# A change to a kernel

A Trainium2 kernel in raw Bass. Each change is traced through the code before it is run; then its result is given, and at the end why.

## The inputs

From the reference program:

~~~python
D_MODEL = 1024
BATCH = 1
SEQ = 512
DEPTH = 1
EPS = 1e-6
SGU_CHUNK = 128
SGU_GROUPS = 8
SGU_WIDTH = D_MODEL
SGU_GROUP_DIM = SGU_WIDTH // SGU_GROUPS
GLA_HEADS = 4
GLA_DK = D_MODEL // 2
GLA_DV = D_MODEL
GLA_HEAD_DK = GLA_DK // GLA_HEADS
GLA_HEAD_DV = GLA_DV // GLA_HEADS
GLA_LOWRANK = 16
GLA_GATE_NORMALIZER = 16.0
GLA_CHUNK = 64
D_FF = -(-(8 * D_MODEL) // (3 * 256)) * 256
IN_SIZES = (SGU_WIDTH, SGU_WIDTH, GLA_DK, GLA_DK, GLA_DV, GLA_DV, GLA_LOWRANK, D_MODEL, D_MODEL)
IN_COLS = 2 * SGU_WIDTH + 2 * GLA_DK + 2 * GLA_DV + GLA_LOWRANK + 2 * D_MODEL
kernel_name = "hybrid_gmlp_gla_gated_merge"
_drawn_inputs = setup_inputs
def setup_inputs(seed: int = 0) -> dict:
    key = jax.random.key(seed)
    ks = jax.random.split(key, 24)
    L = DEPTH
    nrm = jax.random.normal
    def dense(k, fan_in, fan_out):
        return nrm(k, (L, fan_in, fan_out), jnp.float32) * fan_in ** -0.5
    def gain(k, d):
        return 1.0 + 0.05 * nrm(k, (L, d), jnp.float32)
    return {
        "x": nrm(ks[0], (BATCH, SEQ, D_MODEL), jnp.float32),
        "norm1_w": gain(ks[1], D_MODEL),
        "w_in": dense(ks[2], D_MODEL, IN_COLS),
        "b_in": 0.02 * nrm(ks[3], (L, IN_COLS), jnp.float32),
        "sgu_ln_w": gain(ks[4], SGU_WIDTH),
        "sgu_ln_b": 0.02 * nrm(ks[5], (L, SGU_WIDTH), jnp.float32),
        "sgu_w": 0.5 * SGU_CHUNK ** -0.5 * nrm(ks[6], (L, SGU_GROUPS, SGU_CHUNK, SGU_CHUNK), jnp.float32),
        "sgu_b": 1.0 + 0.1 * nrm(ks[7], (L, SGU_GROUPS, SGU_CHUNK), jnp.float32),
        "w_gk2": dense(ks[8], GLA_LOWRANK, GLA_DK),
        "b_gk": 0.1 * nrm(ks[9], (L, GLA_DK), jnp.float32),
        "gla_norm_w": gain(ks[10], GLA_HEAD_DV),
        "w_branch_a": dense(ks[11], SGU_WIDTH, D_MODEL),
        "w_branch_b": dense(ks[12], GLA_DV, D_MODEL),
        "w_out": dense(ks[13], D_MODEL, D_MODEL),
        "norm2_w": gain(ks[14], D_MODEL),
        "w_ffn_gate": dense(ks[15], D_MODEL, D_FF),
        "w_ffn_up": dense(ks[16], D_MODEL, D_FF),
        "w_ffn_down": dense(ks[17], D_FF, D_MODEL),
        "final_norm_w": 1.0 + 0.05 * nrm(ks[18], (D_MODEL,), jnp.float32),
    }
def setup_inputs(seed=0):
    import zlib
    import numpy as np
    out = dict(_drawn_inputs(seed))
    spreads = {}
    factors = {'b_in': 3.514,
     'sgu_ln_w': 8.0,
     'sgu_ln_b': 38.011,
     'b_gk': 4.032,
     'gla_norm_w': 3.379,
     'sgu_b': 2.785,
     'norm2_w': 2.834}
    for name, (base, spread) in spreads.items():
        noise = np.random.default_rng([zlib.crc32(name.encode()), seed]).standard_normal(out[name].shape)
        drawn = base * np.exp(spread * noise) if base else spread * noise
        out[name] = __import__('jax').numpy.asarray(drawn.astype(out[name].dtype))
    for name, factor in factors.items():
        out[name] = (out[name] * factor).astype(out[name].dtype)
    return out
~~~

## The kernel

This version passes the check below. Parts that the changes do not touch are left out, as marked.

~~~python
from contextlib import ExitStack
import numpy as np
import concourse.bass as bass
from concourse import mybir
ALU = mybir.AluOpType
ACT = mybir.ActivationFunctionType
F32 = mybir.dt.float32
F32R = mybir.dt.float32r
BF16 = mybir.dt.bfloat16
U8 = mybir.dt.uint8
P = 128
SEQ = 512
D = 1024
TT = SEQ // P
KD = D // P
HEADS = 4
DK = 128
DV = 256
CHUNK = 64
NCH = SEQ // CHUNK
GROUPS = 8
LOWRANK = 16
DFF = 2816
KF = DFF // P
EPS = 1e-6
GATE_NORM = 16.0
KV_BANKS = (2, 3, 5)
BLK = 2048
HALF = 512
C_U, C_V, C_Q, C_K, C_VG, C_R, C_LR, C_GA, C_GB = 0, 1024, 2048, 2560, 3072, 4096, 5120, 5136, 6160
B_VG = 0
B_QK = 8
B_RU = 12
B_MERGE = 20
B_OUT = 36
B_FFN = 40
FFN_IT = DFF // 256
PAIRS = FFN_IT - 1
HT = SEQ // 2
DOWN_BLKS = KF // 2
B_DOWN = B_FFN + 2
N_BLKS = B_DOWN + DOWN_BLKS
SKIPPED = 2 * PAIRS
K_QK, K_LR, K_R, K_U, K_GA, K_GB, K_BGK, K_GN, K_N1, K_N2, K_END = 0, 8, 9, 17, 25, 33, 41, 45, 47, 55, 63
WARM_UP = 17
KB = 1024
BASE = 16512
def build(nc, x, x_t, wstream, w_lr, cols, vbias, lnw, lnb, sgub, sgu_wt, w_gk2, ident_d, causal_d, finalw, out):
    with ExitStack() as ctx:
        def sb(name, kb, shape, dtype=F32):
            return nc.alloc_sbuf_tensor_at(name, shape, dtype, offset=BASE + int(kb * KB))
        def sem(name):
            return ctx.enter_context(nc.semaphore(name))
        def at(p, k, o=0):
            i, c = p
            return c * k + o if i is None else i * (2 * k) + (c * k + o)
# ... lines 57 to 73 left out
        fw = sb("fw", 108, [P, D])
        p1 = sb("p1", 108, [P, 2 * HT])
        u2 = sb("u2", 110, [P, 2 * HT])
        u3 = sb("u3", 205, [P, 2 * HT])
        xn_in = sb("xn_in", 112, [P, TT, D])
        vbias_bc = sb("vbias_bc", 128, [P, 2, D])
        lnw_bc = sb("lnw_bc", 136, [P, D])
        lnb_bc = sb("lnb_bc", 140, [P, D])
        ya = sb("ya", 112, [P, KD, SEQ])
        yb = sb("yb", 128, [P, KD, SEQ])
        mg_hi = sb("mg_hi", 112, [P, KD, SEQ], F32R)
        mg_lo = sb("mg_lo", 128, [P, KD, SEQ], F32R)
        act = sb("act", 112, [P, KF, SEQ])
        qk = sb("qk", 144, [P, 2 * HEADS, SEQ])
        yb_hi = sb("yb_hi", 144, [P, KD, SEQ], F32R)
        yb_lo = sb("yb_lo", 160, [P, KD, SEQ], F32R)
        hx = sb("hx", 140, [P, KD, SEQ])
        tf = [sb(f"tf{n}", 124 + 4 * n, [P, 4, HT]) for n in range(4)]
        tb_hi = [sb(f"tb_hi{n}", 156 + 8 * n, [P, 4, HT], F32R) for n in range(3)]
        tb_lo = [sb(f"tb_lo{n}", 160 + 8 * n, [P, 4, HT], F32R) for n in range(3)]
        wp = [sb(f"wp{c}", 16 * c, [P, 2, KD, 2 * P]) for c in range(2)]
        SLOT = {"A11": 181, "S1": 189, "A22": 189, "S2": 197, "S4": 197, "S3": 32, "A12": 40}
        op_hi = {n: sb(f"{n}_hi", kb, [P, 2, 4, P], F32R) for n, kb in SLOT.items()}
        op_lo = {n: sb(f"{n}_lo", kb + 4, [P, 2, 4, P], F32R) for n, kb in SLOT.items()}
        sq_junk0 = sb("sq_junk0", 190, [P, D])
        sq_junk = sb("sq_junk", 160, [P, D])
        sq_junk2 = sb("sq_junk2", 176, [P, D])
        g = sb("g", 160, [P, HEADS, SEQ])
        cum = sb("cum", 168, [P, NCH, CHUNK])
        rest = sb("rest", 170, [P, NCH, CHUNK])
        expb = sb("expb", 172, [P, NCH, CHUNK])
        ah = [sb(f"ah{s}", 156 + 4 * s, [P, 2, SEQ], F32R) for s in range(2)]
        al = [sb(f"al{s}", 164 + 4 * s, [P, 2, SEQ], F32R) for s in range(2)]
        ken = sb("ken", 176, [P, TT, P])
        osq = sb("osq", 176, [P, SEQ])
        sct = sb("sct", 178, [P, TT, P])
        vst = sb("vst", 180, [P, TT, DV])
        vns = sb("vns", 184, [P, TT, DV])
        state = sb("state", 188, [P, TT - 1, DV])
        kx = sb("kx", 191, [P, TT, CHUNK])
        rs = sb("rs", 195, [P, SEQ])
        lr_raw = sb("lr_raw", 180, [P, KD, P])
        lr_w = sb("lr_w", 184, [P, KD, P], F32R)
        glr = sb("glr", 192, [P, SEQ], F32R)
        gk2_raw = sb("gk2_raw", 188, [P, HEADS * DK])
        gk2 = sb("gk2", 195, [P, HEADS * DK], F32R)
        zabs = sb("zabs", 180, [P, HEADS, SEQ])
        sg_a = sb("sg_a", 176, [P, 2, SEQ])
        sg_b = sb("sg_b", 180, [P, 2, SEQ])
        prod_a = sb("prod_a", 184, [P, 2, SEQ])
        prod_b = sb("prod_b", 188, [P, 2, SEQ])
        sil = sb("sil", 104, [P, 2, SEQ])
# ... lines 126 to 133 left out
        ms, sd, rstd = small[:, 0:4], small[:, 4:8], small[:, 8:12]
# ... lines 135 to 143 left out
        acc = ctx.enter_context(nc.psum_tensor("acc", [P, 8, HALF], F32))
        bank = [acc[:, b, :] for b in range(8)]
# ... lines 146 to 154 left out
        h_landed, fw_landed, lr_landed = sem("h_landed"), sem("fw_landed"), sem("lr_landed")
# ... lines 156 to 162 left out
        sq_sum, sd_ready, rstd_ready, norm_ready = sem("sq_sum"), sem("sd_ready"), sem("rstd_ready"), sem("norm_ready")
# ... lines 164 to 167 left out
        acc_done, acc_free = sem("acc_done"), sem("acc_free")
# ... lines 169 to 171 left out
        vgelu_ready, bn_ready, bnag_ready, vsd_ready, vrstd_ready, vnorm_ready, vscaled, vn_ready = (
            sem("vgelu_ready"), sem("bn_ready"), sem("bnag_ready"), sem("vsd_ready"), sem("vrstd_ready"),
            sem("vnorm_ready"), sem("vscaled"), sem("vn_ready"))
        cum_ready, rest_ready, exp_ready, decayed = sem("cum_ready"), sem("rest_ready"), sem("exp_ready"), sem("decayed")
        staged, kend_turned, ken_ready = sem("staged"), sem("kend_turned"), sem("ken_ready")
        scores_done, sct_ready, kv_done, state_ready = sem("scores_done"), sem("sct_ready"), sem("kv_done"), sem("state_ready")
        mixed_done, mixed_biased, ya_ready = sem("mixed_done"), sem("mixed_biased"), sem("ya_ready")
        o_done, sq_ready, osq_ready, ms_done, osd_ready, orstd_ready, yb_scaled, yb_ready = (
            sem("o_done"), sem("sq_ready"), sem("osq_ready"), sem("ms_done"), sem("osd_ready"),
            sem("orstd_ready"), sem("yb_scaled"), sem("yb_ready"))
        y_hi_ready = sem("y_hi_ready")
        branch_done, branch_free, prod_ready, msum_ready, mg_hi_ready = (
            sem("branch_done"), sem("branch_free"), sem("prod_ready"), sem("msum_ready"), sem("mg_hi_ready"))
        gate_done, up_done, sil_ready, act_ready = sem("gate_done"), sem("up_done"), sem("sil_ready"), sem("act_ready")
        ah_ready, al_ready = sem("ah_ready"), sem("al_ready")
        k1_landed = [sem(f"k1_landed{c}") for c in range(2)]
        k2_landed = [sem(f"k2_landed{c}") for c in range(2)]
        a21_copied = sem("a21_copied")
        s_formed, op_high, s_low, plain_low = sem("s_formed"), sem("op_high"), sem("s_low"), sem("plain_low")
        t_formed, t_high, t_low = sem("t_formed"), sem("t_high"), sem("t_low")
        product_done, taken, joined = sem("product_done"), sem("taken"), sem("joined")
        silp_ready, pair_ready = sem("silp_ready"), sem("pair_ready")
        first_ms_ready = sem("first_ms_ready")
        h0_low = sem("h0_low")
        y_ready, y_stored = sem("y_ready"), sem("y_stored")
        block = ctx.enter_context(nc.Block())
        def wk(t, s):
            return t[s][:, :].rearrange("p (k n) -> p k n", k=KD)
        def wn(t, s):
            return t[s][:, :].rearrange("p (k n) -> p k n", k=2)
        @block.sync
        def _(sp):
            sp.dma_start(xw[:, 0:2, :], x_t[:, 0:2, :]).then_inc(xt_landed[0], 16)
            sp.dma_start(raw[0][:, 0:D], wstream[0][:, 0:D]).then_inc(first_half_landed, 16)
            sp.dma_start(raw[0][:, D:BLK], wstream[0][:, D:BLK]).then_inc(raw_landed[0], 16)
            sp.dma_start(xw[:, 2:4, :], x_t[:, 2:4, :]).then_inc(xt_landed[1], 16)
            sp.dma_start(raw[1][:, :], wstream[1]).then_inc(raw_landed[1], 16)
            for q in range(2, 4):
                sp.dma_start(xw[:, 2 * q:2 * q + 2, :], x_t[:, 2 * q:2 * q + 2, :]).then_inc(xt_landed[q], 16)
            sp.dma_start(swt[:, :, :], sgu_wt).then_inc(swt_landed, 16)
            for t in range(2):
                sp.dma_start(xn_in[:, t, :], x[t * P:(t + 1) * P, :]).then_inc(x_landed[t], 16)
            sp.wait_ge(block0_low, 1)
            with sp.Fori(1, B_DOWN // 2) as i:
                for s in range(2):
                    sp.wait_ge(hi_ready, i * 2 + (s - 1))
                    sp.wait_ge(lo_ready, i * 2 + (s - 1))
                    sp.dma_start(raw[s][:, :], wstream[bass.ds(i * 2 + s, 1)].rearrange("a p n -> (a p) n")
                                 ).then_inc(raw_landed[s], 16)
            def pair_weights(src, c):
                for hf, landed in enumerate((k1_landed[c], k2_landed[c])):
                    ks = slice(4 * hf, 4 * hf + 4)
                    sp.dma_start(wp[c][:, :, ks, :], src.rearrange("a p (k n) -> p a k n", k=KD)[:, :, ks, :]
                                 ).then_inc(landed, 16)
            def pair_read(p):
                sp.wait_ge(op_high, at(p, 7))
                sp.wait_ge(plain_low, at(p, 3))
                sp.wait_ge(s_formed, at(p, 4))
            sp.wait_ge(hi_ready, B_DOWN)
            sp.wait_ge(lo_ready, B_DOWN)
            pair_weights(wstream[B_DOWN:B_DOWN + 2], 0)
            sp.wait_ge(up_done, 2)
            pair_weights(wstream[B_DOWN + 2:B_DOWN + 4], 1)
            with sp.Fori(1, PAIRS // 2) as i:
                for c in range(2):
                    pair_read((i, c - 1))
                    pair_weights(wstream[bass.ds(i * 4 + (B_DOWN + 2 * c), 2)], c)
            pair_read((None, PAIRS - 1))
            for s in range(2):
                sp.dma_start(raw[s][:, :], wstream[B_DOWN + SKIPPED + s]).then_inc(raw_landed[s], 16)
            with sp.Fori(B_DOWN // 2 + 1, N_BLKS // 2) as i:
                for s in range(2):
                    sp.wait_ge(hi_ready, i * 2 + (s - 1))
                    sp.wait_ge(lo_ready, i * 2 + (s - 1))
                    sp.dma_start(raw[s][:, :], wstream[bass.ds(i * 2 + (SKIPPED + s), 1)].rearrange("a p n -> (a p) n")
                                 ).then_inc(raw_landed[s], 16)
            sp.wait_ge(hi_ready, N_BLKS - 2)
            sp.wait_ge(lo_ready, N_BLKS - 2)
            sp.dma_start(raw[0][:, :], wstream[N_BLKS + SKIPPED - 1]).then_inc(raw_landed[0], 16)
            for t in range(TT - 1):
                sp.wait_ge(y_ready, 2 * t + 2)
                sp.dma_start(out[t * P:(t + 1) * P, :], h[:, t, :]).then_inc(y_stored, 16)
            for hf in range(2):
                sp.wait_ge(y_ready, 2 * TT - 1 + hf)
                hs = slice(hf * HALF, (hf + 1) * HALF)
                sp.dma_start(out[(TT - 1) * P:TT * P, hs], h[:, TT - 1, hs]).then_inc(y_stored, 16)
            sp.wait_ge(y_stored, 16 * (TT + 1))
        @block.gpsimd
        def _(pool):
            def low(b, s, landed):
                pool.wait_ge(raw_landed[s], landed)
                pool.wait_ge(hi_ready, b + 1)
                pool.tensor_tensor(w_lo[s][:, :], raw[s][:, :], w_hi[s][:, :], ALU.subtract).then_inc(lo_ready, 1)
            pool.wait_ge(raw_landed[0], 16)
            pool.wait_ge(hi_ready, 1)
            pool.tensor_tensor(w_lo[0][:, D:BLK], raw[0][:, D:BLK], w_hi[0][:, D:BLK], ALU.subtract).then_inc(lo_ready, 1)
            low(1, 1, 16)
            pool.wait_ge(swt_landed, 16)
            pool.affine_select(out=swt[:, :, :], in_=swt[:, :, :], compare_op=ALU.is_ge, fill=0.0, base=0,
                               pattern=[[0, GROUPS], [1, P]], channel_multiplier=-1).then_inc(swt_masked, 1)
            with pool.Fori(1, B_FFN // 2) as i:
                for s in range(2):
                    low(i * 2 + s, s, i * 16 + 16)
            low(B_FFN, 0, 8 * B_FFN + 16)
            for hf in range(2):
                pool.wait_ge(xt_hi_ready, 4 + hf + 1)
                pool.tensor_tensor(xt_lo[:, 4 * hf:4 * hf + 4, 0:P], hx[:, 4 * hf:4 * hf + 4, 0:P],
                                   xt_hi[:, 4 * hf:4 * hf + 4, 0:P], ALU.subtract).then_inc(h0_low, 1)
            low(B_FFN + 1, 1, 8 * B_FFN + 16)
            def plain(name, c, ks, cs, high):
                pool.wait_ge(op_high, high)
                pool.tensor_tensor(op_lo[name][:, :, :, :], wp[c][:, :, ks, cs], op_hi[name][:, :, :, :], ALU.subtract
                                   ).then_inc(plain_low, 1)
            def a11_low(c, high):
                plain("A11", c, slice(0, 4), slice(0, P), high)
            def a12_low(c, high):
                plain("A12", c, slice(4, 8), slice(0, P), high)
            def a22_low(c, high):
                plain("A22", c, slice(4, 8), slice(P, 2 * P), high)
            def gated_pair(p):
                pool.wait_ge(silp_ready, at(p, 1))
                pool.tensor_tensor(act[:, bass.ds(at(p, 2), 2), :].rearrange("p a (h t) -> p (a h) t", h=2),
                                   silp[:, :, :], cq[:, :, 1, :], ALU.mult).then_inc(pair_ready, 1)
            def pair(p, c, first=False, last=False):
                a12_low(c, at(p, 7, (5 if first else 4) - 7))
                if not first:
                    gated_pair((p[0], p[1] - 1))
                a22_low(c, at(p, 7, 6 - 7))
                if not last:
                    a11_low(1 - c, at(p, 7, 1))
            a11_low(0, 1)
            pair((None, 1), 0, first=True)
            with pool.Fori(1, PAIRS // 2) as i:
                for c in (1, 0):
                    pair((i, 1 - c), c)
            pair((None, PAIRS), 1, last=True)
            pool.wait_ge(product_done, 7 * PAIRS - 3)
            low(B_DOWN, 0, 8 * B_DOWN + 16)
            gated_pair((None, PAIRS))
            low(B_DOWN + 1, 1, 8 * B_DOWN + 16)
            with pool.Fori(B_DOWN // 2 + 1, N_BLKS // 2) as i:
                for s in range(2):
                    low(i * 2 + s, s, i * 16 + 16)
            low(N_BLKS - 1, 0, 16 * (N_BLKS // 2 + 1))
        @block.scalar
        def _(a):
            a.dma_start(par[:, :], cols).then_inc(par_landed, 16)
            a.dma_start(ident[:, :], ident_d).then_inc(ident_landed, 16)
            def high(b, s, landed):
                a.wait_ge(raw_landed[s], landed)
                a.activation(w_hi[s][:, :], raw[s][:, :], ACT.Copy).then_inc(hi_ready, 1)
            def high2(b, s, used, n):
                a.wait_ge(used, n)
                high(b, s, (b - s) * 8 + 16)
            def stats(src, t, junk, n0):
                a.activation(junk[:, :], src, ACT.Square, accum_out=ms[:, t:t + 1]).then_inc(sq_sum, 1)
                a.wait_ge(sq_sum, n0 + t + 1)
                a.activation(sd[:, t:t + 1], ms[:, t:t + 1], ACT.Sqrt, bias=eps, scale=1.0 / D).then_inc(sd_ready, 1)
            def split_turned(t):
                for hf in range(2):
                    a.wait_ge(turned_w, 2 * t + hf + 1)
                    ks, ts = slice(4 * hf, 4 * hf + 4), slice(t * P, (t + 1) * P)
                    a.activation(xt_hi[:, ks, ts], hx[:, ks, ts], ACT.Copy).then_inc(xt_hi_ready, 1)
            def x_high(q):
                a.wait_ge(weighed, 2 * q + 2)
                a.activation(xw_hi[:, 2 * q:2 * q + 2, :], xw[:, 2 * q:2 * q + 2, :], ACT.Copy).then_inc(xw_hi_ready, 1)
            x_high(0)
            a.wait_ge(first_half_landed, 16)
            a.activation(w_hi[0][:, 0:D], raw[0][:, 0:D], ACT.Copy).then_inc(first_half_hi, 1)
            a.wait_ge(raw_landed[0], 16)
            a.activation(w_hi[0][:, D:BLK], raw[0][:, D:BLK], ACT.Copy).then_inc(hi_ready, 1)
            x_high(1)
            high(1, 1, 16)
# ... lines 345 to 364 left out
            a.wait_ge(row_done, 1)
            a.activation(rms_row[:, :], bank[0][:, :], ACT.Copy).then_inc(row_ready, 1)
            for q in range(4):
                a.wait_ge(xw_scaled, 2 * q + 2)
                a.activation(xt_hi[:, 2 * q:2 * q + 2, :], xw[:, 2 * q:2 * q + 2, :], ACT.Copy).then_inc(xt_hi_ready, 1)
            a.wait_ge(lr_landed, 16)
            a.activation(lr_w[:, :, :], lr_raw[:, :, :], ACT.Copy).then_inc(lr_hi_ready, 1)
            a.wait_ge(gk2_landed, 16)
            a.activation(gk2[:, :], gk2_raw[:, :], ACT.Copy).then_inc(gk2_hi_ready, 1)
            for j in range(3):
                high2(6 + j, j % 2, block_used, 3 + j + 1)
            high2(9, 1, acc_done, 16)
            for t in range(TT):
                a.wait_ge(acc_free, 8 + 8 + 2 * t + 2)
                a.activation(vgs[:, 1, t, :], vgs[:, 1, t, :], ACT.Gelu_apprx_tanh).then_inc(vgelu_ready, 1)
            a.wait_ge(lr_done, 1)
            a.activation(glr[:, :], bank[4][:, :], ACT.Identity, bias=par[:, K_LR:K_LR + 1]).then_inc(glr_hi_ready, 1)
            def queries_or_keys(i):
                for j in range(2):
                    for t in range(2):
                        n = 2 * j + t
                        a.wait_ge(tile_done, i * 4 + (n + 1))
                        a.activation(qk[:, i * 4 + n, :], bank[n][:, :], ACT.Identity,
                                     bias=par[:, i * 4 + (K_QK + n):i * 4 + (K_QK + n) + 1]).then_inc(tile_free, 1)
                    high2(i * 2 + (B_QK + 2 + j), j, tile_done, i * 4 + (2 * j + 2))
# ... lines 390 to 394 left out
            a.wait_ge(zabs_ready, HEADS)
            a.activation(zabs[:, :, :], zabs[:, :, :], ACT.Exp, scale=-1.0).then_inc(zexp_ready, 1)
            a.wait_ge(zexp_ready, 1)
            a.activation(zabs[:, :, :], zabs[:, :, :], ACT.Ln, bias=1.0).then_inc(zln_ready, 1)
# ... lines 399 to 401 left out
            with a.Fori(0, HEADS) as i:
                def silu_r(t):
                    a.wait_ge(tile_done, i * 4 + (8 + t + 1))
                    a.activation(yb[:, bass.ds(i * 2 + t, 1), :], bank[t][:, :].unsqueeze(1), ACT.Silu,
                                 bias=par[:, bass.ds(i * 2 + (K_R + t), 1)]).then_inc(tile_free, 1)
                silu_r(0)
                a.wait_ge(cum_ready, i + 1)
                a.activation(expb[:, :, :], cum[:, :, :], ACT.Exp, scale=1.0 / GATE_NORM).then_inc(exp_ready, 1)
                a.wait_ge(rest_ready, i + 1)
                a.activation(rest[:, :, :], rest[:, :, :], ACT.Exp, scale=1.0 / GATE_NORM).then_inc(exp_ready, 1)
                a.activation(cum[:, :, :], cum[:, :, :], ACT.Exp, scale=-1.0 / GATE_NORM).then_inc(exp_ready, 1)
                a.wait_ge(vn_ready, 2 * TT)
                a.activation(vst[:, :, :], vgs[:, 0, :, bass.ds(i * DV, DV)], ACT.Copy).then_inc(staged, 1)
                a.activation(vns[:, :, :], vgs[:, 1, :, bass.ds(i * DV, DV)], ACT.Copy).then_inc(staged, 1)
                silu_r(1)
                high2(i * 2 + (B_RU + 2), 0, tile_done, i * 4 + 10)
# ... lines 418 to 420 left out
                a.wait_ge(kend_turned, i + 1)
                a.activation(ken[:, :, :], bank[4][:, :], ACT.Copy).then_inc(ken_ready, 1)
                a.wait_ge(tile_done, i * 4 + 12)
                a.activation(ya[:, bass.ds(i * 2 + 1, 1), :], bank[1][:, :].unsqueeze(1), ACT.Gelu_apprx_tanh,
# ... lines 425 to 434 left out
            for q in range(2):
                a.activation(ya_hi[:, 4 * q:4 * q + 4, :], ya[:, 4 * q:4 * q + 4, :], ACT.Copy).then_inc(y_hi_ready, 1)
            for q in range(2):
                a.wait_ge(yb_ready, 4 * q + 4)
                a.activation(yb_hi[:, 4 * q:4 * q + 4, :], yb[:, 4 * q:4 * q + 4, :], ACT.Copy).then_inc(y_hi_ready, 1)
            with a.Fori(0, KD // 2) as i:
                for j, (sg, kc) in enumerate(((sg_a, K_GA), (sg_b, K_GB))):
# ... lines 442 to 457 left out
            def stats_h(t):
                a.wait_ge(acc_free, 24 + 2 * t + 2)
                stats(h[:, t, :], t, sq_junk, TT)
            def normalise_h(t):
                a.wait_ge(rstd_ready, TT + t + 1)
                if t >= 2:
                    a.wait_ge(turned, 2 * (t - 1))
                a.activation(hn[:, t % 2, :], h[:, t, :], ACT.Identity, scale=rstd[:, t:t + 1]).then_inc(norm_ready, 1)
            stats_h(0)
            normalise_h(0)
# ... lines 468 to 478 left out
            def t_split(n, dst):
                a.wait_ge(t_formed, n + 1)
                a.activation(dst, tf[n][:, :, :], ACT.Copy).then_inc(t_high, 1)
            def a21_copy(c, landed):
                a.wait_ge(k1_landed[c], landed)
                a.activation(diff, wp[c][:, :, 0:4, P:2 * P], ACT.Copy).then_inc(a21_copied, 1)
            def plain_high(name, c, ks, cs, landed, n):
                a.wait_ge(landed[c], n)
                a.activation(op_hi[name][:, :, :, :], wp[c][:, :, ks, cs], ACT.Copy).then_inc(op_high, 1)
            def a11_high(c, n):
                plain_high("A11", c, slice(0, 4), slice(0, P), k1_landed, n)
            def a12_high(c, n):
                plain_high("A12", c, slice(4, 8), slice(0, P), k2_landed, n)
            def a22_high(c, n):
                plain_high("A22", c, slice(4, 8), slice(P, 2 * P), k2_landed, n)
            def s_high(name, src, formed):
                a.wait_ge(s_formed, formed)
                a.activation(op_hi[name][:, :, :, :], src, ACT.Copy).then_inc(op_high, 1)
            def gate(t):
                a.wait_ge(gate_done, t + 1)
                a.activation(sil[:, t, :], bank[t][:, :], ACT.Silu).then_inc(sil_ready, 1)
# ... lines 500 to 512 left out
            def pair_silu(p):
                a.wait_ge(joined, at(p, 5))
                a.wait_ge(taken, at(p, 2))
                a.activation(silp[:, :, :], cq[:, :, 0, :], ACT.Silu).then_inc(silp_ready, 1)
            def take_p1(p, first=False):
                a.wait_ge(product_done, at(p, 7, 1 - 7))
                if not first:
                    a.wait_ge(joined, at(p, 5, 1 - 10))
                a.activation(p1[:, :], bank[0][:, :], ACT.Copy).then_inc(taken, 1)
            def take_c11(p, first=False):
                a.wait_ge(product_done, at(p, 7, 5 - 7))
                if not first:
                    a.wait_ge(pair_ready, at(p, 1, -1))
                a.activation(cq[:, 0, :, :], bank[0][:, :].rearrange("p (g t) -> p g t", g=2), ACT.Copy).then_inc(taken, 1)
            def act_high(m, s):
                a.activation(ah[s][:, :, :], act[:, bass.ds(m * 2, 2), :], ACT.Copy).then_inc(ah_ready, 1)
            def pair(p, c, n, nn, first=False, last=False):
                if not first:
# ... lines 531 to 560 left out
            a.wait_ge(act_ready, 2)
            pair((None, PAIRS), 1, 8 * PAIRS, 0, last=True)
            pair_silu((None, PAIRS))
            a.wait_ge(pair_ready, PAIRS)
            a.dma_start(fw[:, :], finalw.partition_broadcast(P)).then_inc(fw_landed, 16)
            high2(B_DOWN + 2, 0, block_used, 9 + 1)
            act_high(2, 0)
            with a.Fori(0, 4) as i:
                for s in range(2):
                    high2(i * 2 + (B_DOWN + 3 + s), 1 - s, block_used, i * 2 + (9 + 2 + s))
                    act_high(i * 2 + (3 + s), 1 - s)
            a.activation(warm[1], eps, ACT.Sqrt)
            for t in range(TT):
                a.wait_ge(acc_free, 32 + 2 * t + 1)
                a.activation(sq_junk2[:, 0:HALF], h[:, t, 0:HALF], ACT.Square, accum_out=ms[:, t:t + 1]).then_inc(sq_sum, 1)
                a.wait_ge(sq_sum, 2 * TT + 2 * t + 1)
                a.activation(first_ms[:, t:t + 1], ms[:, t:t + 1], ACT.Identity, bias=eps, scale=1.0 / D
                             ).then_inc(first_ms_ready, 1)
                a.wait_ge(acc_free, 32 + 2 * t + 2)
                a.activation(sq_junk2[:, HALF:D], h[:, t, HALF:D], ACT.Square, accum_out=second_sum[:, t:t + 1]).then_inc(sq_sum, 1)
                a.wait_ge(sq_sum, 2 * TT + 2 * t + 2)
                a.wait_ge(first_ms_ready, t + 1)
                a.activation(sd[:, t:t + 1], second_sum[:, t:t + 1], ACT.Sqrt, bias=first_ms[:, t:t + 1], scale=1.0 / D
                             ).then_inc(sd_ready, 1)
        @block.vector
        def _(v):
            v.memset(eps, EPS).then_inc(eps_set, 1)
            v.memset(keep[:, :], 1.0).then_inc(keep_set, 1)
            v.memset(ones_dv[:, :], 1.0 / DV).then_inc(ones_set, 1)
            v.wait_ge(keep_set, 1)
            v.memset(keep[:, :].rearrange("p (c t) -> p c t", t=CHUNK)[:, :, 0:1], 0.0).then_inc(keep_set, 1)
            v.wait_ge(par_landed, 16)
            def weigh_turned(t):
                for hf in range(2):
                    n = 2 * t + hf
                    v.wait_ge(turned, n + 1)
                    ks = slice(4 * hf, 4 * hf + 4)
                    w = par[:, K_N2 + 4 * hf:K_N2 + 4 * hf + 4].unsqueeze(2).broadcast_to([P, 4, P])
                    v.tensor_tensor(hx[:, ks, t * P:(t + 1) * P], bank[2 * t + hf][:, :].rearrange("p (k t) -> p k t", k=4), w, ALU.mult
                                    ).then_inc(turned_w, 1)
            def low_turned(t):
                for hf in range(2):
                    v.wait_ge(xt_hi_ready, 4 + 2 * t + hf + 1)
                    ks, ts = slice(4 * hf, 4 * hf + 4), slice(t * P, (t + 1) * P)
                    v.tensor_tensor(xt_lo[:, ks, ts], hx[:, ks, ts], xt_hi[:, ks, ts], ALU.subtract).then_inc(xt_ready, 1)
            for q in range(4):
                v.wait_ge(xt_landed[q], 16)
                for k in (2 * q, 2 * q + 1):
                    v.tensor_scalar(xw[:, k, :], xw[:, k, :], par[:, K_N1 + k:K_N1 + k + 1], None, ALU.mult
# ... lines 610 to 617 left out
            for t in range(TT):
                v.wait_ge(sd_ready, t + 1)
                v.reciprocal(rstd[:, t:t + 1], sd[:, t:t + 1]).then_inc(rstd_ready, 1)
                v.wait_ge(rstd_ready, t + 1)
                v.tensor_scalar(rms_diag[:, t, :], ident[:, :], rstd[:, t:t + 1], float(DV), ALU.mult, ALU.mult
                                ).then_inc(diag_ready, 1)
            v.wait_ge(vbias_landed, 16)
            def values(i):
                for t in range(TT):
                    for hf in range(2):
                        v.wait_ge(acc_done, i * 8 + (2 * t + hf + 1))
                        cs = slice(hf * HALF, (hf + 1) * HALF)
                        v.scalar_tensor_tensor(vgs[:, i, t, cs], bank[2 * t + hf][:, :], rstd[:, t:t + 1],
                                               vbias_bc[:, i, cs], ALU.mult, ALU.add).then_inc(acc_free, 1)
            values(0)
            v.wait_ge(row_ready, 1)
            for k in range(KD):
                v.tensor_tensor(xw[:, k, :], xw[:, k, :], rms_row[:, :], ALU.mult).then_inc(xw_scaled, 1)
            for q in range(4):
                ks = slice(2 * q, 2 * q + 2)
# ... lines 638 to 654 left out
            v.scalar_tensor_tensor(glr[c1, :], bank[4][c1, :], par[c1, K_LR:K_LR + 1], glr[c1, :],
                                   ALU.add, ALU.subtract).then_inc(glr_ready, 1)
            for t in range(TT):
                v.wait_ge(vgelu_ready, t + 1)
                for hf in range(2):
                    v.bn_stats(bnst[:, t, hf, :], vgs[:, 1, t, hf * HALF:(hf + 1) * HALF]).then_inc(bn_ready, 1)
                v.wait_ge(bn_ready, 2 * t + 2)
                v.bn_aggr(bnag[:, t, :], bnst[:, t, :, :]).then_inc(bnag_ready, 1)
            for hd in range(HEADS):
                v.wait_ge(zabs_ready, hd + 1)
                v.tensor_scalar(g[:, hd, :], bank[4 + hd][:, :], par[:, K_BGK + hd:K_BGK + hd + 1], 0.0,
                                ALU.add, ALU.min).then_inc(zmin_ready, 1)
            v.wait_ge(zln_ready, 1)
            v.wait_ge(zmin_ready, HEADS)
            v.tensor_tensor(g[:, :, :], g[:, :, :], zabs[:, :, :], ALU.subtract).then_inc(g_ready, 1)
            v.wait_ge(vsd_ready, 1)
            v.reciprocal(rstd[:, :], sd[:, :]).then_inc(vrstd_ready, 1)
            v.wait_ge(vrstd_ready, 1)
            v.wait_ge(ln_landed, 32)
            for t in range(TT):
                v.tensor_scalar(vgs[:, 1, t, :], vgs[:, 1, t, :], bnag[:, t, 0:1], rstd[:, t:t + 1],
                                ALU.subtract, ALU.mult).then_inc(vnorm_ready, 1)
            for t in range(TT):
                v.wait_ge(vnorm_ready, t + 1)
                v.tensor_tensor(vgs[:, 1, t, :], vgs[:, 1, t, :], lnw_bc[:, :], ALU.mult).then_inc(vscaled, 1)
            for t in range(TT):
                v.wait_ge(vscaled, t + 1)
                v.tensor_tensor(vgs[:, 1, t, :], vgs[:, 1, t, :], lnb_bc[:, :], ALU.add).then_inc(vn_ready, 2)
            v.wait_ge(g_ready, 1)
            v.wait_ge(keep_set, 2)
# ... lines 685 to 687 left out
            with v.Fori(0, HEADS) as i:
                v.tensor_tensor_scan(cum[:, :, :].rearrange("p c t -> p (c t)"), keep[:, :],
                                     g[:, bass.ds(i, 1), :].rearrange("p a t -> p (a t)"), 0.0,
                                     ALU.mult, ALU.add).then_inc(cum_ready, 1)
                v.wait_ge(cum_ready, i + 1)
                v.tensor_tensor(rest[:, :, :], cum[:, :, CHUNK - 1:CHUNK].broadcast_to([P, NCH, CHUNK]), cum[:, :, :],
# ... lines 694 to 698 left out
                ends = decay.rearrange("p (t c) -> p t c", c=2)
                v.tensor_tensor(pair_decay[:, :].unsqueeze(2), ends[:, :, 0:1], ends[:, :, 1:2], ALU.mult).then_inc(decayed, 1)
                v.scalar_tensor_tensor(expb[:, :, :].rearrange("p c t -> p (c t)"),
                                       qk[:, bass.ds(i, 1), :].rearrange("p a t -> p (a t)"), DK ** -0.5,
                                       expb[:, :, :].rearrange("p c t -> p (c t)"), ALU.mult, ALU.mult).then_inc(decayed, 1)
                v.wait_ge(exp_ready, i * 3 + 2)
                kh = qk[:, bass.ds(i + HEADS, 1), :].rearrange("p a (c t) -> p (a c) t", t=CHUNK)
                halves = rest[:, :, :].rearrange("p (t c) s -> p t c s", c=2)
                v.tensor_tensor(kx[:, :, :], qk[:, bass.ds(i + HEADS, 1), :].rearrange("p a (t s) -> p (a t) s", s=P)[:, :, 0:CHUNK],
                                halves[:, :, 0, :], ALU.mult).then_inc(decayed, 1)
                v.wait_ge(decayed, i * 7 + 4)
                v.tensor_tensor(halves[:, :, 0, :], halves[:, :, 0, :], ends[:, :, 1:2].broadcast_to([P, TT, CHUNK]), ALU.mult
# ... lines 711 to 730 left out
                def gate_mixed(q):
                    v.wait_ge(mixed_done, i * 2 + (q + 1))
                    m = bank[4 - q][:, :].rearrange("p (n t) -> p n t", n=TT)
                    v.tensor_tensor(m, m, sgub_bc[:, bass.ds(i * 2 + q, 1), :].broadcast_to([P, TT, P]), ALU.add
                                    ).then_inc(mixed_biased, 1)
                    v.wait_ge(mixed_biased, i * 2 + (q + 1))
                    v.wait_ge(tile_free, i * 4 + (4 + 8 + 3 + q))
                    yg = ya[:, bass.ds(i * 2 + q, 1), :].rearrange("p a t -> p (a t)")
                    v.tensor_tensor(yg, yg, bank[4 - q][:, :], ALU.mult).then_inc(ya_ready, 1)
# ... lines 740 to 777 left out
            def residual(t, n0):
                for hf in range(2):
                    v.wait_ge(acc_done, n0 + 2 * t + hf + 1)
                    hs = h[:, t, hf * HALF:(hf + 1) * HALF]
                    v.tensor_tensor(hs, bank[2 * t + hf][:, :], hs, ALU.add).then_inc(acc_free, 1)
            v.wait_ge(h_landed, 16)
            def rstd_h(t):
                v.wait_ge(sd_ready, TT + t + 1)
                v.reciprocal(rstd[:, t:t + 1], sd[:, t:t + 1]).then_inc(rstd_ready, 1)
            residual(0, 16)
            rstd_h(0)
# ... lines 789 to 803 left out
            def t_low_of(n, dst, high):
                v.wait_ge(t_high, n + 1)
                v.tensor_tensor(dst, tf[n][:, :, :], high, ALU.subtract).then_inc(t_low, 1)
            def form_s1(c, landed, copied):
                v.wait_ge(a21_copied, copied)
                v.wait_ge(k2_landed[c], landed)
                v.tensor_tensor(chain, diff, wp[c][:, :, 4:8, P:2 * P], ALU.add).then_inc(s_formed, 1)
            def form_s3(c):
                v.tensor_tensor(diff, wp[c][:, :, 0:4, 0:P], diff, ALU.subtract).then_inc(s_formed, 1)
            def form_s2(c):
                v.tensor_tensor(chain, chain, wp[c][:, :, 0:4, 0:P], ALU.subtract).then_inc(s_formed, 1)
            def form_s4(c):
                v.tensor_tensor(chain, wp[c][:, :, 4:8, 0:P], chain, ALU.subtract).then_inc(s_formed, 1)
            def s_low_of(name, src, high):
                v.wait_ge(op_high, high)
                v.tensor_tensor(op_lo[name][:, :, :, :], src, op_hi[name][:, :, :, :], ALU.subtract).then_inc(s_low, 1)
# ... lines 820 to 828 left out
            def first_gated(t):
                v.wait_ge(sil_ready, t + 1)
                v.wait_ge(up_done, t + 1)
                v.tensor_tensor(act[:, t, :], bank[2 + t][:, :], sil[:, t, :], ALU.mult).then_inc(act_ready, 1)
            v.tensor_tensor(tf[2][:, :, :], b22, b12, ALU.subtract).then_inc(t_formed, 1)
            t_low_of(1, tb_lo[1][:, :, :], tb_hi[1][:, :, :])
# ... lines 835 to 845 left out
            def join_u2(p):
                v.wait_ge(product_done, at(p, 7, 3 - 7))
                v.wait_ge(taken, at(p, 2, -1))
                v.tensor_tensor(u2[:, :], bank[1][:, :], p1[:, :], ALU.add).then_inc(joined, 1)
            def join_u3(p):
                v.wait_ge(product_done, at(p, 7, 4 - 7))
                v.wait_ge(joined, at(p, 5, 1 - 5))
                v.tensor_tensor(u3[:, :], bank[3][:, :], u2[:, :], ALU.add).then_inc(joined, 1)
            def quarter(n, b, u):
                return v.tensor_tensor(cq[:, n, :, :], bank[b][:, :].rearrange("p (g t) -> p g t", g=2),
                                       u[:, :].rearrange("p (g t) -> p g t", g=2), ALU.add)
            def join_c22(p, first=False):
                if not first:
                    v.wait_ge(pair_ready, at(p, 1, -1))
                v.wait_ge(joined, at(p, 5, 2 - 5))
                quarter(3, 2, u3).then_inc(joined, 1)
            def join_c21(p):
                v.wait_ge(product_done, at(p, 7, 6 - 7))
                quarter(2, 3, u2).then_inc(joined, 1)
            def join_c12(p):
                v.wait_ge(product_done, at(p, 7))
                quarter(1, 2, u2).then_inc(joined, 1)
            def act_low(m, s):
                v.wait_ge(ah_ready, m + 1)
                v.tensor_tensor(al[s][:, :, :], act[:, bass.ds(m * 2, 2), :], ah[s][:, :, :], ALU.subtract
                                ).then_inc(al_ready, 1)
# ... lines 872 to 883 left out
                if last:
                    act_low(0, 0)
                join_u3(p)
                join_c22(p, first)
                if last:
                    act_low(1, 1)
                if not last:
                    form_s3(1 - c)
                join_c21(p)
                if not last:
                    s_low_of("S1", chain, at(p, 7, 2))
                    s_low_of("S3", diff, at(p, 7, 3))
                    v.wait_ge(s_low, at(p, 4, 1))
            pair((None, 1), 0, 16, first=True)
            with v.Fori(1, PAIRS // 2) as i:
                pair((i, 0), 1, i * 16 + 16)
                pair((i, 1), 0, i * 16 + 16)
            pair((None, PAIRS), 1, 0, last=True)
            join_c12((None, PAIRS))
            act_low(2, 0)
            with v.Fori(0, 4) as i:
                for s in range(2):
                    act_low(i * 2 + (3 + s), 1 - s)
            v.wait_ge(fw_landed, 16)
            def finish(t):
                v.wait_ge(sd_ready, 2 * TT + t + 1)
                v.reciprocal(rstd[:, t:t + 1], sd[:, t:t + 1]).then_inc(rstd_ready, 1)
                v.wait_ge(rstd_ready, 2 * TT + t + 1)
                for hf in range(2):
                    hs = slice(hf * HALF, (hf + 1) * HALF)
                    v.scalar_tensor_tensor(h[:, t, hs], h[:, t, hs], rstd[:, t:t + 1], fw[:, hs], ALU.mult, ALU.mult
                                           ).then_inc(y_ready, 1)
            residual(0, 24)
            finish(0)
            residual(1, 24)
            residual(2, 24)
            finish(1)
            residual(3, 24)
            finish(2)
            finish(3)
        @block.tensor
        def _(pe):
            def turn(src, dst0, t):
                pe.wait_ge(norm_ready, t + 1)
                for hf in range(2):
                    for k in range(4):
                        c = (4 * hf + k) * P
                        last = pe.transpose(bank[dst0 + hf][:, k * P:(k + 1) * P], src[:, c:c + P], ident[:, :])
                    last.then_inc(turned, 1)
            def arrived(b):
                pe.wait_ge(hi_ready, b + 1)
                pe.wait_ge(lo_ready, b + 1)
            def tile_T(dst, wh, wl, t, rh, rl, ts=slice(0, SEQ)):
                cs = slice(t * P, (t + 1) * P)
                for k in range(KD):
                    pe.matmul(dst, wh[:, k, cs], rh[:, k, ts], start=(k == 0), stop=False)
                    pe.matmul(dst, wh[:, k, cs], rl[:, k, ts], start=False, stop=False)
                    last = pe.matmul(dst, wl[:, k, cs], rh[:, k, ts], start=False, stop=(k == KD - 1))
                return last
            def block_N(s, lh, ll, first, last, before=None, between=None, order=range(TT)):
                wh, wl = wn(w_hi, s), wn(w_lo, s)
                for t in order:
                    if before is not None:
                        before(t)
                    for hf in range(2):
# ... lines 949 to 955 left out
                        if last:
                            mm.then_inc(acc_done, 1)
                        if between is not None and hf == 0:
                            between(t)
# ... lines 960 to 981 left out
            for b in range(1, B_QK):
# ... lines 983 to 986 left out
                if b == 4:
                    pe.wait_ge(diag_ready, TT)
                    pe.wait_ge(acc_free, 8 + 1)
                    for t in range(TT):
                        mm = pe.matmul(bank[0][:, t * P:(t + 1) * P], ones_dv[:, :], rms_diag[:, t, :], start=True, stop=True)
                    mm.then_inc(row_done, 1)
                def free(t):
                    if b == 4:
                        pe.wait_ge(acc_free, 8 + 2 * t + 2)
                        if t == 0:
                            pe.wait_ge(row_ready, 1)
# ... lines 998 to 1002 left out
            pe.wait_ge(ident_landed, 16)
            pe.wait_ge(acc_free, 8 + 8 + 5)
            for k in range(KD):
                pe.matmul(bank[4][:, :], lr_w[:, k, :], xt_hi[:, k, :], start=(k == 0), stop=False)
                mm = pe.matmul(bank[4][:, :], lr_w[:, k, :], xt_lo[:, k, :], start=False, stop=(k == KD - 1))
            mm.then_inc(lr_done, 1)
            def queries_or_keys(i):
                for j in range(2):
                    arrived(i * 2 + (B_QK + j))
                    for t in range(2):
                        n = 2 * j + t
                        pe.wait_ge(tile_free, i * 4 + (n + 1))
                        tile_T(bank[n][:, :], wk(w_hi, j), wk(w_lo, j), t, xt_hi, xt_lo).then_inc(tile_done, 1)
            pe.wait_ge(acc_free, 8 + 16)
            pe.sem_inc(tile_free, 4)
            queries_or_keys(0)
# ... lines 1019 to 1027 left out
                def gate_tile(j, t):
                    n = 2 * j + t
                    pe.wait_ge(tile_free, i * 4 + (8 + n + 3))
                    tile_T(bank[t][:, :], wk(w_hi, j), wk(w_lo, j), t, xt_hi, xt_lo).then_inc(tile_done, 1)
                def mix(q):
                    w = swt[:, bass.ds(i * 2 + q, 1), :].rearrange("p a t -> p (a t)")
                    for n in range(TT):
                        mm = pe.matmul(bank[4 - q][:, n * P:(n + 1) * P], vns[:, n, q * P:(q + 1) * P], w,
                                       start=True, stop=True)
                    mm.then_inc(mixed_done, 1)
# ... lines 1038 to 1102 left out
                def products_read(t):
                    if j == 0 and t >= 2:
                        pe.wait_ge(prod_ready, 2 * KD - 2 + 2 * (t - 2))
                def turn_h(t):
                    if j == 3 and t >= 2:
                        turn(hn[:, t - 2, :], 2 * (t - 2), t - 2)
# ... lines 1109 to 1131 left out
            def product(name, x, b, start):
                wh, wl = op_hi[name], op_lo[name]
                for g in range(2):
                    dst = bank[b][:, g * HT:(g + 1) * HT]
                    for k in range(4):
                        pe.matmul(dst, wh[:, g, k, :], x[0][:, k, :], start=(start and g == 0 and k == 0), stop=False,
                                  skip_group_check=True)
                        pe.matmul(dst, wh[:, g, k, :], x[1][:, k, :], start=False, stop=False, skip_group_check=True)
                        mm = pe.matmul(dst, wl[:, g, k, :], x[0][:, k, :], start=False, stop=(k == 3),
                                       skip_group_check=True)
                mm.then_inc(product_done, 1)
# ... lines 1143 to 1181 left out
            def down(m, s, first=False, last=False):
                arrived(m + B_DOWN)
                pe.wait_ge(al_ready, m + 1)
                def free(t):
                    if first and t == 0:
                        pe.wait_ge(taken, 2 * PAIRS)
                    if first and t == 1:
                        pe.wait_ge(joined, 5 * PAIRS)
                block_N(s, ah[s], al[s], first, last, free)
# ... lines 1191 to 1196 left out
def _t_block(w, c0):
    return w[:, c0:c0 + 256].reshape(KD, P, 256).transpose(1, 0, 2).reshape(P, BLK)
def _n_block(w, j, c0=0):
    return w[256 * j:256 * (j + 1), c0:c0 + D].reshape(2, P, D).transpose(1, 0, 2).reshape(P, BLK)
def _tiles(v):
    return v.reshape(-1, P).T
def _four(a, axis, n=4):
    shape = list(a.shape)
    shape[axis] = P
    out = np.zeros(shape, a.dtype)
    for c in range(n):
        at = [slice(None)] * a.ndim
        at[axis] = slice(32 * c, 32 * c + LOWRANK)
        out[tuple(at)] = a
    return out
def kernel(x, norm1_w, w_in, b_in, sgu_ln_w, sgu_ln_b, sgu_w, sgu_b, w_gk2, b_gk, gla_norm_w,
# ... lines 1213 to 1253 left out
    aps = {k: nc.dram_tensor(k, a.shape, mybir.dt.from_np(a.dtype), kind="ExternalInput").ap() for k, a in arrays.items()}
    aps["out"] = nc.dram_tensor("out", (SEQ, D), F32, kind="ExternalOutput").ap()
# ... lines 1256 to 1259 left out
~~~

## The check

Each version is built for the chip and then run in the instruction-level simulator with its race detector on. The run must end, and the outputs must be finite and agree with the reference within bounds. A version can fail by a data race, a semaphore race, a deadlock, NaN or inf, wrong values, a read of memory that it has not written, or a refusal by the build. The simulator fills memory that was never written with NaN and refuses most reads of bytes that still belong to an earlier tile. The race detector takes semaphore waits and drains, with what follows from them, as order. Queue order serves between TensorE's matmuls and transposes, except in the row-tile case below; on another engine it does not order a compute instruction's write after an earlier compute instruction's read, whatever the distance. It also counts as data races, when nothing orders them, two engines on one PSUM bank and 32-partition quadrant, reads included; two matmuls from different row tiles of one tiling mode into one bank and quadrant; and two Pool instructions in which different Q7 cores both read or both write the same 16 partitions, the cores being counted from each operand's start partition. A wait on an engine's compute instruction covers its earlier compute instructions. Most reads of SBUF or PSUM bytes last written under another tensor's name are refused, padding included.

## Change 1, to the kernel above

~~~diff
--- before.py
+++ after.py
@@ -98,6 +98,7 @@
         sq_junk0 = sb("sq_junk0", 190, [P, D])
         sq_junk = sb("sq_junk", 160, [P, D])
         sq_junk2 = sb("sq_junk2", 176, [P, D])
+        weighed_h = sb("weighed_h", 181, [P, HALF])
         g = sb("g", 160, [P, HEADS, SEQ])
         cum = sb("cum", 168, [P, NCH, CHUNK])
         rest = sb("rest", 170, [P, NCH, CHUNK])
@@ -193,7 +194,7 @@
         silp_ready, pair_ready = sem("silp_ready"), sem("pair_ready")
         first_ms_ready = sem("first_ms_ready")
         h0_low = sem("h0_low")
-        y_ready, y_stored = sem("y_ready"), sem("y_stored")
+        left_ready, right_ready, last_weighed, y_stored = sem("left_ready"), sem("right_ready"), sem("last_weighed"), sem("y_stored")
         block = ctx.enter_context(nc.Block())
         def wk(t, s):
             return t[s][:, :].rearrange("p (k n) -> p k n", k=KD)
@@ -249,10 +250,11 @@
             sp.wait_ge(lo_ready, N_BLKS - 2)
             sp.dma_start(raw[0][:, :], wstream[N_BLKS + SKIPPED - 1]).then_inc(raw_landed[0], 16)
             for t in range(TT - 1):
-                sp.wait_ge(y_ready, 2 * t + 2)
+                sp.wait_ge(left_ready, t + 1)
+                sp.wait_ge(right_ready, t + 1)
                 sp.dma_start(out[t * P:(t + 1) * P, :], h[:, t, :]).then_inc(y_stored, 16)
-            for hf in range(2):
-                sp.wait_ge(y_ready, 2 * TT - 1 + hf)
+            for hf, ready in enumerate((left_ready, right_ready)):
+                sp.wait_ge(ready, TT)
                 hs = slice(hf * HALF, (hf + 1) * HALF)
                 sp.dma_start(out[(TT - 1) * P:TT * P, hs], h[:, TT - 1, hs]).then_inc(y_stored, 16)
             sp.wait_ge(y_stored, 16 * (TT + 1))
@@ -313,6 +315,13 @@
                 for s in range(2):
                     low(i * 2 + s, s, i * 16 + 16)
             low(N_BLKS - 1, 0, 16 * (N_BLKS // 2 + 1))
+            pool.wait_ge(fw_landed, 16)
+            for t in range(2):
+                pool.wait_ge(rstd_ready, 2 * TT + t + 1)
+                pool.scalar_tensor_tensor(h[:, t, HALF:D], h[:, t, HALF:D], rstd[:, t:t + 1], fw[:, HALF:D], ALU.mult, ALU.mult
+                                          ).then_inc(right_ready, 1)
+            pool.wait_ge(acc_free, 32 + 7)
+            pool.tensor_tensor(weighed_h[:, :], h[:, 3, 0:HALF], fw[:, 0:HALF], ALU.mult).then_inc(last_weighed, 1)
         @block.scalar
         def _(a):
             a.dma_start(par[:, :], cols).then_inc(par_landed, 16)
@@ -582,6 +591,9 @@
                 a.wait_ge(first_ms_ready, t + 1)
                 a.activation(sd[:, t:t + 1], second_sum[:, t:t + 1], ACT.Sqrt, bias=first_ms[:, t:t + 1], scale=1.0 / D
                              ).then_inc(sd_ready, 1)
+            a.wait_ge(last_weighed, 1)
+            a.wait_ge(rstd_ready, 3 * TT)
+            a.activation(h[:, 3, 0:HALF], weighed_h[:, :], ACT.Copy, scale=rstd[:, 3:4]).then_inc(left_ready, 1)
         @block.vector
         def _(v):
             v.memset(eps, EPS).then_inc(eps_set, 1)
@@ -905,22 +917,32 @@
                 for s in range(2):
                     act_low(i * 2 + (3 + s), 1 - s)
             v.wait_ge(fw_landed, 16)
-            def finish(t):
+            def add_half(t, hf):
+                v.wait_ge(acc_done, 24 + 2 * t + hf + 1)
+                hs = h[:, t, hf * HALF:(hf + 1) * HALF]
+                v.tensor_tensor(hs, bank[2 * t + hf][:, :], hs, ALU.add).then_inc(acc_free, 1)
+            def root(t):
                 v.wait_ge(sd_ready, 2 * TT + t + 1)
                 v.reciprocal(rstd[:, t:t + 1], sd[:, t:t + 1]).then_inc(rstd_ready, 1)
+            def scale_half(t, hf, ready):
                 v.wait_ge(rstd_ready, 2 * TT + t + 1)
-                for hf in range(2):
-                    hs = slice(hf * HALF, (hf + 1) * HALF)
-                    v.scalar_tensor_tensor(h[:, t, hs], h[:, t, hs], rstd[:, t:t + 1], fw[:, hs], ALU.mult, ALU.mult
-                                           ).then_inc(y_ready, 1)
-            residual(0, 24)
-            finish(0)
-            residual(1, 24)
-            residual(2, 24)
-            finish(1)
-            residual(3, 24)
-            finish(2)
-            finish(3)
+                hs = slice(hf * HALF, (hf + 1) * HALF)
+                v.scalar_tensor_tensor(h[:, t, hs], h[:, t, hs], rstd[:, t:t + 1], fw[:, hs], ALU.mult, ALU.mult
+                                       ).then_inc(ready, 1)
+            add_half(0, 0)
+            add_half(0, 1)
+            for t in range(2):
+                add_half(t + 1, 0)
+                root(t)
+                scale_half(t, 0, left_ready)
+                add_half(t + 1, 1)
+            add_half(3, 0)
+            root(2)
+            add_half(3, 1)
+            scale_half(2, 0, left_ready)
+            scale_half(2, 1, right_ready)
+            root(3)
+            scale_half(3, 1, right_ready)
         @block.tensor
         def _(pe):
             def turn(src, dst0, t):
~~~

### Trace

1. Hunks in order.
 - A tensor `weighed_h` is added at KB 181, [P, 512] F32, 2 KB per partition.
 - `y_ready` is replaced by `left_ready`, `right_ready` and `last_weighed`.
 - SP's store loop waits on both sides for t = 0..2, then on one side per half for t = 3.
 - Pool gains two `scalar_tensor_tensor` on the right halves of h rows 0 and 1, and one product into `weighed_h`.
 - ScalarE gains one Copy with a pointer scale into `h[:, 3, 0:HALF]`.
 - VectorE's tail is reordered into `add_half`, `root` and `scale_half`, touching banks 0..7, `acc_done`, `acc_free`, `sd_ready` and `rstd_ready`.

2. Space of `weighed_h`: bytes 181..183 KB. `sq_junk2` covers 176..180, `ah` 156..164, `al` 164..172 and `u3` 205..207, so none of the live tail buffers meet it. The A11 high operand (181..185) does share the bytes. Could PE still be reading A11? Pool writes only after `pool.wait_ge(acc_free, 32 + 7)`. The 39th increment comes from a VectorE add that waited on `acc_done` 31, a matmul issued after every product. PE's reads are covered. The single read of `weighed_h` follows `a.wait_ge(last_weighed, 1)`, under the same name. This place closes.

3. Order of the adds on VectorE, written out: (0,0), (0,1), (1,0), root 0, scale(0,left), (1,1), (2,0), root 1, scale(1,left), (2,1), (3,0), root 2, (3,1), scale(2,left), scale(2,right), root 3, scale(3,right). The adds stay in the order (t, hf), so `acc_free` goes 33, 34, ..., 40 with the meaning it had. `acc_done` thresholds run 25..32, as `residual(t, 24)` had them. The inside of `block_N` is partly left out, but the thresholds are unchanged.

4. Can a root wait for ever? root 0 needs `sd_ready` 9, whose Sqrt needs `acc_free` 34, the second add, already issued. root 1 needs 36, the add (1,1), issued before it. root 2 needs 38, the add (2,1), issued before it though (3,1) is not. root 3 needs 40, the add (3,1), also earlier. Pool's `acc_free` 39 is the add (3,0). ScalarE waits on `last_weighed` only after all its Sqrt work, so it holds back no root. No cycle exists.

5. Data order on h. Pool's write of `h[:, t, HALF:D]` waits for `rstd_ready` 9 + t. That reciprocal waited for the Sqrt, which waited for `sq_sum` 2*TT + 2t + 2, so both Square reads are finished, and both adds before them. VectorE's scalings of rows 0, 1 and 2, and of row 3's right half, rest on the same chain. For `h[:, 3, 0:HALF]`, ScalarE writes after `last_weighed` (Pool's read is done) and after `rstd_ready` 12, hence after its own Square. Pool and VectorE write disjoint halves in rows 0 and 1. No overlap there.

6. Operands. Pool reads h, `rstd` and `fw`, all SBUF, with no PSUM, which the GPSIMD rules require. `fw` is awaited by `pool.wait_ge(fw_landed, 16)`. `rstd[:, t:t + 1]` is a [P,1] pointer scalar. The Trainium skill does not say whether Pool takes the scalar-tensor-tensor form; a small doubt remains. The ScalarE Copy has a pointer scale, and the ScalarE page gives scale as an immediate or a per-partition pointer. Arithmetic: (h·fw)·rstd equals (h·rstd)·fw up to rounding.

7. `left_ready`: VectorE increments for rows 0, 1 and 2, ScalarE for row 3. Could ScalarE's increment meet SP's wait for 1, 2 or 3? ScalarE first waits for `rstd_ready` 3 * TT = 12, made by root 3. Root 3 stands after `scale_half(2, 0, left_ready)` in VectorE's queue, and a wait on an engine's compute instruction covers its earlier compute instructions. The three VectorE increments precede the fourth.

8. `right_ready`: Pool increments for rows 0 and 1, VectorE for rows 2 and 3. SP waits for 1, then 2, then 3, then 4. Is VectorE's first increment, from `scale_half(2, 1, right_ready)`, ordered after Pool's two? What VectorE waits for before it: `rstd_ready` 11 (its own), `sd_ready` 11 (ScalarE), `acc_done` up to 32 (PE), `fw_landed`. ScalarE's Sqrts for rows 0..2 wait on `acc_free`, `sq_sum` and `first_ms_ready`, never on Pool's new instructions. PE's last block needs `lo_ready` from `low(N_BLKS - 1, ...)`, which sits ahead of the new Pool work and so says nothing of it. The only semaphore that reports past the new Pool work, apart from `right_ready`, is `last_weighed`, awaited by ScalarE after its fourth Sqrt and never passed to VectorE.

9. Following that: let Pool be slow. After root 0 and root 1, VectorE goes on through rows 2 and 3 and increments `right_ready` from 0 to 1. SP, with `left_ready` already 3, passes `sp.wait_ge(right_ready, 1)` on VectorE's row-2 increment and starts the store of row 0 while Pool has not written `h[:, 0, HALF:D]`. With row 3's right increment it could pass 2 as well. On usual timing Pool comes first, as each of its operations starts several VectorE instructions earlier; yet nothing orders it. The wait for 1 can be met by increments of two unordered engines. The waits for 3 and 4 are less exposed: 4 needs all of them, while 3 can be met by Pool's first plus VectorE's two.

10. Remaining places. The last wait, `y_stored` 16 * (TT + 1) = 80, matches three full-row stores and two halves. No printed use of `y_ready` is left. Adjacent Pool instructions use all 128 partitions from partition 0, so each core keeps its own 16.

11. Weighing: the waits of SP on `right_ready` for 1 and 2 can be met by either Pool's or VectorE's increments, with no path between the two engines. The resulting unordered DMA read of h against Pool's write is a consequence of it. Values on usual timing would be right, and there is no deadlock. The forecast is a semaphore race on `right_ready`, with a data race on h as the neighbouring reading and Pool's instruction form as a small remaining risk.

Verdict before the run: it fails with a semaphore race (chance of passing: 7 in 100).

### Result

The version was refused by the build.

~~~text
ValueError: I-457: Engine Pool is invalid for TensorScalarPtr instruction. Must be DVE. A scalar_tensor_tensor runs only on the Vector engine (DVE), and the compiler refuses the program. Use nc.vector.scalar_tensor_tensor
  line 1278, in kernel: build(nc, **aps)
  line 261, in build: @block.gpsimd
  line 321, in _: pool.scalar_tensor_tensor(h[:, t, HALF:D], h[:, t, HALF:D], rstd[:, t:t + 1], fw[:, HALF:D], ALU.mult, ALU.mult
~~~

## Trying a fix

The message refuses `pool.scalar_tensor_tensor` (line 321, under `@block.gpsimd`): a `scalar_tensor_tensor` runs only on VectorE. The change set this off by moving the right halves of rows 0 and 1 to Pool; step 6 left the form as a doubt. Pool already runs `tensor_tensor`, so two products, the first with `rstd` broadcast, keep the work there. The second reads what the first wrote and needs a wait: `last_weighed` can count both first products, so ScalarE must then wait for 3. No other printed Pool line has the refused form. Behind the refusal stands the fault of steps 8 and 9 on `right_ready`; VectorE must wait for Pool's two increments before its first, since it already waits for nothing Pool does there.

~~~diff
--- before.py
+++ after.py
@@ -319,6 +319,8 @@
             for t in range(2):
                 pool.wait_ge(rstd_ready, 2 * TT + t + 1)
-                pool.scalar_tensor_tensor(h[:, t, HALF:D], h[:, t, HALF:D], rstd[:, t:t + 1], fw[:, HALF:D], ALU.mult, ALU.mult
-                                          ).then_inc(right_ready, 1)
+                pool.tensor_tensor(h[:, t, HALF:D], h[:, t, HALF:D], rstd[:, t:t + 1].broadcast_to([P, HALF]), ALU.mult
+                                   ).then_inc(last_weighed, 1)
+                pool.wait_ge(last_weighed, t + 1)
+                pool.tensor_tensor(h[:, t, HALF:D], h[:, t, HALF:D], fw[:, HALF:D], ALU.mult).then_inc(right_ready, 1)
             pool.wait_ge(acc_free, 32 + 7)
             pool.tensor_tensor(weighed_h[:, :], h[:, 3, 0:HALF], fw[:, 0:HALF], ALU.mult).then_inc(last_weighed, 1)
@@ -592,5 +594,5 @@
                 a.activation(sd[:, t:t + 1], second_sum[:, t:t + 1], ACT.Sqrt, bias=first_ms[:, t:t + 1], scale=1.0 / D
                              ).then_inc(sd_ready, 1)
-            a.wait_ge(last_weighed, 1)
+            a.wait_ge(last_weighed, 3)
             a.wait_ge(rstd_ready, 3 * TT)
             a.activation(h[:, 3, 0:HALF], weighed_h[:, :], ACT.Copy, scale=rstd[:, 3:4]).then_inc(left_ready, 1)
@@ -941,4 +943,5 @@
             add_half(3, 1)
             scale_half(2, 0, left_ready)
+            v.wait_ge(right_ready, 2)
             scale_half(2, 1, right_ready)
             root(3)
~~~

Pool now uses only `tensor_tensor`. `last_weighed` reaches 1, 2 and 3 from Pool alone. Pool's two `right_ready` increments need only `rstd_ready` 9 and 10, made earlier in VectorE's queue, so VectorE's new wait cannot deadlock, and its increments follow Pool's. The broadcast follows the shape VectorE already uses. Remaining risks are the Copy with a pointer scale, which the build had not yet reached, and left-out tensors that may share the bytes of `weighed_h`; both look small. Chance of passing: 85 in 100.

The patched version passed the check.

The run confirms that the build takes both products on Pool and that the check finds no race; the patched version was not run on a chip. It cures the fault. Given up: VectorE's row 2 right half, and what follows it in VectorE's queue, waits for Pool, and Pool runs two products where the change had one instruction. "Pool now uses only `tensor_tensor`" is false, as `affine_select` remains. "VectorE must wait" is too strong: a separate semaphore for Pool's increments could serve. That Pool's two `right_ready` increments "need only `rstd_ready` 9 and 10" is false: they also need `fw_landed`, Pool's own `last_weighed` counts and the work ahead of them in Pool's queue. None of these waits for anything that VectorE's new wait holds back, so the conclusion on deadlock stands. The three edits were not tested singly.

## Why change 1 failed

By the build's message, a `scalar_tensor_tensor` runs only on the Vector engine; before the change every printed one was issued on `v`, in `finish` for these halves. A second rule, which is not what the build refused, concerns counts: an increment that a wait for at least a count did not count is safe when ordered after that wait or after the counted increments, and in change 1 VectorE's increments of `right_ready` are ordered after neither. The old `y_ready` was raised by VectorE alone.

On a chip. The build refuses this version, so no program exists and nothing reaches a chip.

The trace in hindsight. Step 6 went wrong: it left Pool's instruction form as "a small doubt", and step 11 ranked it last, so the forecast and the verdict of a semaphore race named the wrong failure. A build refusal comes before any race. The printed passing code was a warning, though no proof: its printed Pool compute instructions are `tensor_tensor` and `affine_select`, while each printed `scalar_tensor_tensor` is on `v`. That should have kept the doubt large.

Steps 8 and 9 name a second fault, `right_ready` raised by both Pool and VectorE with no order between them. Their reasoning holds against the printed lines, but the refusal came first and that fault was never run. The patched version does not have it: `v.wait_ge(right_ready, 2)` puts VectorE's two increments after Pool's two, so SP's waits for 1 and 2 are met by Pool. The other counts, such as `acc_free` 39 for the add (3,0), recount correctly.

To carry over. When a change moves an instruction to another engine, check first that the new engine accepts that exact instruction form. A `scalar_tensor_tensor` moved to Pool is refused by the build, whatever its operands and waits.
